# A change to a kernel

A Trainium2 kernel in raw Bass. Each change is traced through the code before it is run; then its result is given, and at the end why.

## The inputs

From the reference program:

~~~python
D_MODEL = 1024
BATCH = 1
SEQ = 256
DEPTH = 2
N_MIXERS = 2
N_HEADS = 16
HEAD_DIM = D_MODEL // N_HEADS
BLOCK_Q = 128
POOL_WINDOWS = (2, 4, 8, 16)
N_POOL_GROUPS = len(POOL_WINDOWS)
POOL_GROUP = D_MODEL // N_POOL_GROUPS
D_FF = 2816
PLE_DIM = 256
EPS = 1e-6
CHUNK = 64
Q_BLOCK = 128
ROPE_THETA = 10000.0
LN_EPS = 1e-5
RMS_EPS = 1e-6
DN_ALPHA = (2 * DEPTH) ** 0.25
DN_BETA = (8 * DEPTH) ** -0.25
N_MLA = (DEPTH + 1) // 2
N_DSA = DEPTH // 2
MLA_HEADS = 8
MLA_NOPE = 128
MLA_ROPE = 64
MLA_V = 128
MLA_Q_RANK = 384
MLA_KV_RANK = 256
MLA_IN = MLA_Q_RANK + MLA_KV_RANK + MLA_ROPE
DSA_HEADS = 8
DSA_HEAD_DIM = D_MODEL // DSA_HEADS
IDX_HEADS = 8
IDX_DIM = 64
DSA_TOPK_MAX = 256
DSA_HD = DSA_HEADS * DSA_HEAD_DIM
DSA_IN = 3 * DSA_HD + IDX_HEADS * IDX_DIM + IDX_DIM + IDX_HEADS
PEER_HEADS = 8
PEER_NKEYS = 128
PEER_EXPERTS = PEER_NKEYS * PEER_NKEYS
PEER_QDIM = 256
PEER_TOPK = 16
PEER_TOK_BLOCK = 128
_drawn_inputs = setup_inputs
def setup_inputs(seed=0):
    out = dict(first_inputs(seed))
    for name, value in second_inputs(seed + 1).items():
        if name != "x":
            out[name + "_2"] = value
    return out
def setup_inputs(seed=0):
    import zlib
    import numpy as np
    out = dict(_drawn_inputs(seed))
    spreads = {}
    factors = {'q_norm': 3.008,
     'k_norm': 3.19,
     'norm_ple': 3.528,
     'mla_q_norm_2': 8.0,
     'mla_kv_norm_2': 8.0}
    for name, (base, spread) in spreads.items():
        noise = np.random.default_rng([zlib.crc32(name.encode()), seed]).standard_normal(out[name].shape)
        drawn = base * np.exp(spread * noise) if base else spread * noise
        out[name] = __import__('jax').numpy.asarray(drawn.astype(out[name].dtype))
    for name, factor in factors.items():
        out[name] = (out[name] * factor).astype(out[name].dtype)
    return out
~~~

## The kernel

This version passes the check below. Parts that the changes do not touch are left out, as marked.

~~~python
import numpy as np
from contextlib import ExitStack, contextmanager
import concourse.bass as bass
from concourse import mybir
F32 = mybir.dt.float32
F32R = mybir.dt.float32r
U32 = mybir.dt.uint32
ALU = mybir.AluOpType
ACT = mybir.ActivationFunctionType
AX_X = mybir.AxisListType.X
P = 128
D = 1024
T = 256
TB = T // P
HALVES = 2
PARTS = TB * HALVES
KD = D // P
DEPTH = 2
D_FF = 2816
FC = D_FF // P
HEADS, HD = 16, 64
WINDOWS = (2, 4, 8, 16)
EPS, LN_EPS = 1e-6, 1e-5
ALPHA = (2 * DEPTH) ** 0.25
Q_RANK, KV_RANK, ROPE = 384, 256, 64
H2 = 8
IDX = 64
KEEP = min(256, T // 4)
NK = 128
K16 = 16
UNIT = 1024
RAW, SPLIT = 6, 4
PAIR = 384
NEG = -1e30
# ... lines 35 to 40 stand in the diff
G_LN = G_NORM + 8 * KD
N_CONST = G_LN + 2 * DEPTH * 2 * KD
ARENA = NK * T
A_Q, A_K, A_V, A_QT, A_KT = 0, 2048, 4096, 6144, 8192
A_STAY, A_LOGW = 10240, 16384
A_LN, A_SOFT = 22528, 25600
A_STICKC, A_TERMS = 27136, 27776
A_FFN = 24576
A_XN, A_SQ = 28672, 30720
A_POOLC, A_SCALE = 10240, 12288
M_C, M_QR, M_ROT, M_QRT, M_KRD, M_KRT, M_RA, M_RB, M_SM, M_PT, M_ROPE = (
    0, 2048, 3072, 10240, 11264, 11520, 12288, 13312, 16384, 19456, 27136)
S_I, S_IROT, S_IT, S_KID, S_KIT, S_RA, S_RB, S_SM, S_PT, S_QROT, S_KROT, S_IDX, S_ROPE, S_RELU, S_W, S_SEL = (
    12288, 13568, 10240, 11264, 11520, 14592, 16640, 18688, 21760, 24832, 18688, 26880, 27648, 30720,
    31488, 32256)
E_Q, E_SK, E_S = 0, 4096, 28672
X_P0, X_P1, X_CA, X_CB, X_I1, X_I2, X_G = 0, 256, 512, 768, 1024, 1280, 1536
STICK_COLS, ROPE_COLS = PAIR + 2 * P, 768
def unit_plan():
    ffn = 3 * FC
    plan = []
    for i in range(DEPTH):
        plan += [("ffn", ffn)]
        plan += [("qkv", 3 * KD), ("wo", KD)] if i == 0 else [("pool", KD), ("grp", 2)]
        plan += [("ffn", ffn), ("gate", KD), ("ple", 3)]
    plan += [("mla_in", KD), ("mla_qr", 2), ("mla_qn", 3), ("mla_kn", 2), ("mla_v", 2), ("mla_o", KD)]
    plan += [("peer_q", 16), ("down", NK), ("up", NK)]
    plan += [("dsa_in", 4 * KD), ("dsa_o", KD)]
    plan += [("peer_q", 16), ("down", NK), ("up", NK)]
    return plan
SPREAD = 8
PAIRS = 3
POOL_HOT, ACT_HOT = 2, 2
TOPK_STEPS = 14
KEPT_MLA = 3 + 1 + 1
N_UNITS = sum(n for _, n in unit_plan()) + SPLIT
N_UNITS += N_UNITS % RAW
def unit_at(name, n):
    at = 0
    for part, count in unit_plan():
        if part == name:
            if n == 0:
                return at
            n -= 1
        at += count
    raise ValueError(name)
DOWN_1, UP_1 = unit_at("down", 1), unit_at("up", 1)
QUERY_1 = unit_at("peer_q", 1)
FFN_AT = [unit_at("ffn", n) for n in range(2 * DEPTH)]
FFN_HEAD, FFN_TURNS = 4, 3 * (FC - 2)
def source(u):
    for at in FFN_AT:
        if at + FFN_HEAD <= u < at + FFN_HEAD + FFN_TURNS:
            return u - 2 if (u - at - FFN_HEAD) % 3 == 2 else u + 1
    return u
RELAY_IN, RELAY_OUT = 6, 6
A_RELAY_IN, A_RELAY_OUT = 0, 6144
RELAY_PLAN = [2] + [2, 1] * 10 + [0]
PER_FFN = sum(RELAY_PLAN)
ITEMS = TB * H2
PICKS = ITEMS * K16
ROW_RING, DIAG_RING, GROUP = 9, 8, 2
COPIES_MLA, COPIES_UP = 16, 96
FIRST_SLOT, FIRST_PIECES, PAIRED = 1, (4, 3, 2), 35
def topk_plan():
    pieces = [(j, 0) for j in range(9)]
    for n in range(1, ITEMS):
        pieces += [(j, n) for j in range(3)]
        if n > 1:
            pieces += [(7, n - 1), (8, n - 1)]
        pieces += [(j, n) for j in range(3, 7)]
    pieces += [(7, ITEMS - 1), (8, ITEMS - 1)]
    plan = [[] for _ in range(FIRST_SLOT)]
    at = 0
    while at < len(pieces):
        u = len(plan) - FIRST_SLOT
        n = FIRST_PIECES[u] if u < len(FIRST_PIECES) else 2 if at < PAIRED else 1
        plan.append(pieces[at:at + n])
        at += n
    return plan + [[]] * (2 * H2 + NK - len(plan))
# ... lines 121 to 127 left out
GROUPS = [range(p, p + GROUP) for p in range(0, PICKS - SINGLES, GROUP)] + [range(p, p + 1)
                                                                              for p in range(PICKS - SINGLES, PICKS)]
PAIRED_GROUPS = (PICKS - SINGLES) // GROUP
# ... lines 131 to 134 left out
        self.eng, self.at, self.step, self.i = eng, dict(start), {}, None
# ... lines 136 to 138 left out
    def after(self, sem, n=1):
        self.at[sem.name] = self.at.get(sem.name, 0) + n
# ... lines 141 to 154 left out
def program(nc, stream, x_in_dram, consts, stickc, poolc, scalec, ropec, lnc, subkeys, out):
    with ExitStack() as ctx:
# ... lines 157 to 161 left out
        second_hot = ctx.enter_context(nc.sbuf_tensor("second_hot", [P, HOT, 4, NK], F32))
        raw = ctx.enter_context(nc.sbuf_tensor("raw", [P, RAW, UNIT], F32))
        split_room = ctx.enter_context(nc.sbuf_tensor("split_room", [P, SPLIT, UNIT], F32))
        def in_place(name, shape, offset):
            return nc.alloc_sbuf_tensor_at(name, shape, F32R, offset=offset)
        act_both = in_place("act_both", [P, 2, KD, T], hots_at)
        act_hi, act_lo = act_both[:, 0], act_both[:, 1]
        w_lo = in_place("w_lo", [P, RAW, UNIT], raw_at)
        w_hi = in_place("w_hi", [P, SPLIT, UNIT], raw_at + 4 * RAW * UNIT)
        h_hi = in_place("h_hi", [P, 2, T], base + 4 * (A_FFN + 4 * T))
        h_lo = in_place("h_lo", [P, 2, T], base + 4 * (A_FFN + 6 * T))
        def sb(name, shape, dt=F32):
            return ctx.enter_context(nc.sbuf_tensor(name, shape, dt))
        def sem(name):
            return ctx.enter_context(nc.semaphore(name))
        x = sb("x", [P, TB, D])
        cst = sb("cst", [P, N_CONST])
        zero = sb("zero", [1, P], F32R)
        small = sb("small", [P, 96])
        stats = sb("stats", [P, 48])
        pad = sb("pad", [P, 2048])
        hot = sb("hot", [P, 4, T])
        rank = sb("rank", [P, 112])
        rank_u = sb("rank_u", [P, 80], U32)
        ps = ctx.enter_context(nc.psum_tensor("ps", [P, 8, 512], F32))
        landed = [sem(f"landed{s}") for s in range(RAW)]
        hi_done = sem("hi_done")
        lo_done = sem("lo_done")
        unit_used = sem("unit_used")
        x_in = [sem(f"x_in{b}") for b in range(TB)]
        consts_in, stick_in, pool_in, rope_in, ln_in, subkeys_in = (
            sem(n) for n in ("consts_in", "stick_in", "pool_in", "rope_in", "ln_in", "subkeys_in"))
        first_ln_in = sem("first_ln_in")
        act_step = sem("act_step")
        sigma_ready = sem("sigma_ready")
        dve_step = sem("dve_step")
        x_ready = sem("x_ready")
        stat_ready = sem("stat_ready")
        mean_ready = sem("mean_ready")
        part_done = sem("part_done")
        var_ready = sem("var_ready")
        rstd_ready = sem("rstd_ready")
        scale_ready = sem("scale_ready")
        rows_ready = sem("rows_ready")
        turned = sem("turned")
        turned_hi = sem("turned_hi")
        act_ready = sem("act_ready")
        turned_kept = sem("turned_kept")
        acc_kept = sem("acc_kept")
        low_kept = sem("low_kept")
        sum_ready = sem("sum_ready")
        silu_done = sem("silu_done")
        h_ready = sem("h_ready")
        h_hi_ready = sem("h_hi_ready")
        h_lo_ready = sem("h_lo_ready")
        z_done = sem("z_done")
        ln_done = sem("ln_done")
        terms_ready = sem("terms_ready")
        size_done = sem("size_done")
        stay_ready = sem("stay_ready")
        c_done = sem("c_done")
        w_exp = sem("w_exp")
        o_done = sem("o_done")
        o_hi = sem("o_hi")
        i_done = sem("i_done")
        relu_done = sem("relu_done")
        relu_used = sem("relu_used")
        s_done = sem("s_done")
        s_used = sem("s_used")
        max_ready = sem("max_ready")
        e_done = sem("e_done")
        p_ready = sem("p_ready")
        p_turned = sem("p_turned")
        p_kept = sem("p_kept")
        scores_done = sem("scores_done")
        work_kept = sem("work_kept")
        scores_taken = sem("scores_taken")
        best_ready = sem("best_ready")
        gates_exp = sem("gates_exp")
        eh_hi = sem("eh_hi")
# ... lines 242 to 248 stand in the diff
        out_done = sem("out_done")
        relay_in = [sem(f"relay_in{s}") for s in range(RELAY_IN)]
        relay_out = [sem(f"relay_out{s}") for s in range(RELAY_OUT)]
        relay_turned = sem("relay_turned")
        query_kept = sem("query_kept")
        score_kept = sem("score_kept")
        index_ready = sem("index_ready")
        row_in = [sem(f"row_in{s}") for s in range(ROW_RING)]
        up_copied = [sem(f"up_copied{s}") for s in range(2)]
        dot_done = sem("dot_done")
        gelu_done = sem("gelu_done")
        weight_ready = sem("weight_ready")
        diag_ready = sem("diag_ready")
        up_used = sem("up_used")
        x_turned = sem("x_turned")
        query_in = [sem(f"query_in{u}") for u in range(2 * H2)]
        ident = cst[:, IDENT:IDENT + P]
        iota = cst[:, IOTA:IOTA + P]
        def area(at, n):
            return arena[:, at:at + n]
        def tok(at, n):
            return area(at, TB * n).rearrange("p (b n) -> p b n", b=TB)
        def blk(at, n, w=T):
            return area(at, n * w).rearrange("p (k t) -> p k t", k=n)
        def acc(s, n=D):
            return ps[:, 4 * s:4 * s + 4, :].rearrange("p (b h) c -> p b (h c)", b=TB)[:, :, 0:n]
        sq = tok(A_SQ, D)
        xT = blk(A_XN, KD)
        q_tok, k_tok, v_tok = tok(A_Q, D), tok(A_K, D), tok(A_V, D)
        qT, kT = blk(A_QT, KD), blk(A_KT, KD)
        silu, prod = blk(A_FFN, 2), blk(A_FFN + 2 * T, 2)
        gate_up_sum, gate_up_low = blk(A_FFN + 8 * T, 2, 2 * T), blk(A_FFN + 12 * T, 2, 2 * T)
        def two(a):
            return a.rearrange("p (n t) -> p n t", n=2)
        keep = arena[:, :].rearrange("p (c t) -> p c t", t=T)
        stay, logw = blk(A_STAY, HEADS, PAIR), blk(A_LOGW, HEADS, PAIR)
        sigma = tok(A_Q, D)
        ln_g, ln_b = pad[:, 0:D], pad[:, D:2 * D]
        N_PAIRS = HEADS // 2
        stick_ring = blk(A_LN, 8, PAIR)
        neg_tri, neg_ones = area(A_TERMS, P), area(A_TERMS + P, P)
        neg_mask = area(A_TERMS + 2 * P, P)
        def logit(p):
            r = 2 * (p % 4)
            return ps[:, r:r + 2, 0:PAIR]
        def mixed(p):
            r = 2 * (p % 4)
            return ps[:, r:r + 2, PAIR:PAIR + P]
        def sizes(p):
            return stick_ring[:, 2 * (p % 4):2 * (p % 4) + 2, :]
        QUERY_SLOTS = RAW + SPLIT + 2
        query_x = first_hot.rearrange("p s n k -> p (s n k)").rearrange("p (k t) -> p k t", t=T)
        query_room = second_hot.rearrange("p s n k -> p (s n k)")
        def query_unit(u):
            s = u % QUERY_SLOTS
            if s < RAW:
                return raw[:, (QUERY_1 + s) % RAW, :]
            if s < RAW + SPLIT:
                return split_room[:, s - RAW, :]
            at = UNIT * (s - RAW - SPLIT)
            return query_room[:, at:at + UNIT]
        near = pad[:, 0:HOT * 4 * NK].rearrange("p (s n) -> p s n", n=NK)
        gate_cells = nc.dram_tensor("gate_cells", [NK * NK * T, 1], F32)
        token = sb("token", [P, TB])
        cell, experts = hot[:, 0, :].bitcast(U32), hot[:, 1, :]
        both_rows = nc.dram_tensor("both_rows", [NK * NK, 2 * D], F32)
        index = area(E_INDEX, PICKS).bitcast(U32)
        dots, gelus, gates, weights = (hot[:, n, :] for n in range(4))
        diags, row = blk(E_DIAG, DIAG_RING, NK), blk(E_ROWS, ROW_RING, 2 * D)
        def half(h):
            return slice(D // HALVES * h, D // HALVES * h + D // HALVES)
        def column(n):
            return PICKS // TB * (n % TB) + K16 * (n // TB)
        def item_units(n):
            u = Q_EARLY + n
            return [] if n % 2 or u >= 2 * H2 else [v for v in (u, u + 1) if v < 2 * H2]
        block = ctx.enter_context(nc.Block())
        @block.sync
        def _(sp):
            for b in range(TB):
                sp.dma_start(x[:, b, :], x_in_dram[P * b:P * b + P, :]).then_inc(x_in[b], 16)
            sp.dma_start(cst[:, :], consts).then_inc(consts_in, 16)
            for u in range(RAW):
                sp.dma_start(raw[:, u, :], stream[source(u)]).then_inc(landed[u], 16)
            def feed(first, end):
                turns = (end - first) // RAW
                if turns:
                    with sp.Fori(0, turns) as i:
                        for u in range(first, first + RAW):
                            sp.wait_ge(unit_used, i * RAW + (u - RAW + 1))
                            sp.dma_start(raw[:, u % RAW, :], stream[i * RAW + source(u)]).then_inc(landed[u % RAW], 16)
                for u in range(first + RAW * turns, end):
                    sp.wait_ge(unit_used, u - RAW + 1)
                    sp.dma_start(raw[:, u % RAW, :], stream[source(u)]).then_inc(landed[u % RAW], 16)
            at = RAW
            for f in FFN_AT:
                if at < f + FFN_HEAD:
                    feed(at, f + FFN_HEAD)
                    at = f + FFN_HEAD
                feed(at, f + FFN_HEAD + FFN_TURNS)
                at = f + FFN_HEAD + FFN_TURNS
            feed(at, QUERY_1)
            for u in range(2 * H2):
                if u < RAW:
                    sp.wait_ge(unit_used, QUERY_1 + u - RAW + 1)
                elif u < QUERY_SLOTS:
                    sp.wait_ge(unit_used, QUERY_1)
                else:
                    sp.wait_ge(unit_used, QUERY_1 + u - QUERY_SLOTS + 1)
                sp.dma_start(query_unit(u), stream[QUERY_1 + u]).then_inc(query_in[u], 16)
            sp.wait_ge(x_ready, PARTS * 4 * DEPTH + TB * 2 * DEPTH)
            sp.dma_start(out.rearrange("(b p) d -> p b d", b=TB), x[:, :, :]).then_inc(out_done, 16)
            sp.wait_ge(out_done, 16)
        @block.gpsimd
        def _(pool):
            t = Tally(pool)
            pool.wait_ge(consts_in, 16)
            def power(src, dst, n, ready=rstd_ready):
                pool.wait_ge(var_ready, t.after(var_ready))
                pool.tensor_tensor(small[:, dst:dst + n], small[:, src:src + n],
                                   cst[:, HALF:HALF + 1].broadcast_to([P, n]), ALU.pow).then_inc(ready, 1)
            def norm(ready=rstd_ready):
                for b in range(TB):
                    power(b, 16 + b, 1, ready)
            def x_changed(n=PARTS):
                pool.wait_ge(x_ready, t.after(x_ready, n))
            def relay(f):
                first = f * PER_FFN
                def load(n):
                    s = (first + n) % RELAY_IN
                    if n >= RELAY_IN:
                        pool.wait_ge(relay_turned, first + n - RELAY_IN + 1)
                    pool.dma_start(area(A_RELAY_IN + UNIT * s, UNIT),
                                   stream[DOWN_1 + first + n]).then_inc(relay_in[s], 16)
                for n in range(RELAY_IN):
                    load(n)
                for n in range(PER_FFN):
                    s = (first + n) % RELAY_OUT
                    pool.wait_ge(relay_turned, first + n + 1)
                    for a in range(4):
                        rows = both_rows[P * (first + n):P * (first + n) + P, T * a:T * a + T]
                        pool.dma_start(rows.rearrange("(c r) k -> r c k", r=32),
                                       arena[32 * a:32 * a + 32, A_RELAY_OUT + UNIT * s:A_RELAY_OUT + UNIT * s + UNIT]
                                       .rearrange("r (c k) -> r c k", c=4)).then_inc(relay_out[s], 16)
                    if n + RELAY_IN < PER_FFN:
                        load(n + RELAY_IN)
            def relayed(f):
                for s in range(RELAY_OUT):
                    pool.wait_ge(relay_out[s], 64 * len(range(s, (f + 1) * PER_FFN, RELAY_OUT)))
            def blank():
                pool.wait_ge(blank_ready, 1)
                cells = gate_cells.rearrange("(n p f) o -> n p (f o)", p=P, f=4 * T)
                for n in range(NK * NK * T // (P * 4 * T)):
                    pool.dma_start(cells[n], hot[:, :, :].rearrange("p n t -> p (n t)")).then_inc(blanked, 16)
            def scatter_gates():
# ... lines 404 to 419 stand in the diff
                    pool.dma_start(hot[:, c % GATE_RING, :], rows[c]).then_inc(gates_in[c % GATE_RING], 16)
                    copy_up(copies[len(copies) * c // NK:len(copies) * (c + 1) // NK])
                    if c == NK // 2:
                        x_changed(TB)
                        pool.dma_start(pad[:, :], lnc[1]).then_inc(ln_in, 16)
            def copy_up(units):
                for n in units:
                    if n >= 2:
                        pool.wait_ge(up_copied[n % 2], 16 * (n // 2))
                    pool.dma_start(both_rows[P * n:P * n + P, D:2 * D], stream[UP_1 + n]).then_inc(up_copied[n % 2], 16)
            def gather():
                for s in range(2):
                    pool.wait_ge(up_copied[s], 16 * NK // 2)
                for n in range(ITEMS):
                    pool.wait_ge(index_ready, n + 1)
                    for k in range(K16):
                        p = K16 * n + k
                        if p >= ROW_RING:
                            pool.wait_ge(up_used, p - ROW_RING + 1)
                        at = bass.IndirectOffsetOnAxis(ap=index[:, p:p + 1], axis=0)
                        pool.indirect_dma_start(row[:, p % ROW_RING, :], None, both_rows[:, :],
                                                at).then_inc(row_in[p % ROW_RING], 16)
            for i in range(DEPTH):
                norm()
                relay(2 * i)
                x_changed()
                norm(scale_ready)
                relayed(2 * i)
                if i == 0:
                    pool.dma_start(area(A_STICKC, STICK_COLS), stickc).then_inc(stick_in, 16)
                else:
                    pool.dma_start(area(A_POOLC, 2048), poolc).then_inc(pool_in, 16)
                    pool.dma_start(area(A_SCALE, D), scalec).then_inc(pool_in, 16)
                if i == 0:
                    power(32, 64, 32)
                    power(32, 64, 32)
                    blank()
                x_changed()
                norm()
                relay(2 * i + 1)
                x_changed()
                norm(scale_ready)
                relayed(2 * i + 1)
                x_changed()
            for i in range(DEPTH):
                at = M_ROPE if i == 0 else S_ROPE
                pool.dma_start(area(at, ROPE_COLS), ropec).then_inc(rope_in, 16)
                if i == 1:
                    pool.dma_start(pad[:, :], lnc[2 * i]).then_inc(ln_in, 16)
                if i == 0:
                    power(0, 16, 4)
                    copy_up(range(COPIES_MLA))
                else:
                    copy_up(range(COPIES_MLA + COPIES_UP, NK))
                norm()
                pool.dma_start(area(E_SK, 2048), subkeys[i]).then_inc(subkeys_in, 16)
                if i == 1:
                    t.skip(x_ready, TB)
                if i == 1:
                    gather()
                    pool.dma_start(pad[:, :], lnc[2 * i + 1]).then_inc(ln_in, 16)
                    norm()
                    x_changed(TB)
                    continue
                scatter_gates()
                load_gates(range(COPIES_MLA, COPIES_MLA + COPIES_UP))
                norm()
                x_changed(TB)
        @block.scalar
        def _(act):
            t = Tally(act, {unit_used.name: -SPLIT})
            units = [0]
            def step(ins):
                ins.then_inc(act_step, 1)
                act.wait_ge(act_step, t.after(act_step))
            def split(n=1):
                for _ in range(n):
                    u = units[0]
                    units[0] += 1
                    act.wait_ge(landed[u % RAW], t.after(landed[u % RAW], 16))
# ... lines 500 to 634 left out
            def exp_gates(n, at):
                act.wait_ge(best_ready, t.after(best_ready))
                e = gates[:, at:at + K16]
# ... lines 638 to 645 left out
            def gathered():
# ... lines 647 to 652 left out
                def diagonals(g):
                    act.wait_ge(weight_ready, g + 1)
                    for p in GROUPS[g]:
                        if p >= DIAG_RING:
                            act.wait_ge(up_used, p - DIAG_RING + 1)
                        act.activation(diags[:, p % DIAG_RING, :], ident, ACT.Copy,
                                       scale=weights[:, p:p + 1]).then_inc(diag_ready, 1)
# ... lines 660 to 664 left out
                for n in range(ITEMS):
                    units = item_units(n)
                    for g in range(K16 // GROUP):
                        pair = K16 // GROUP * n + g
# ... lines 669 to 672 left out
                        if g == (2 if n else 3) and n + 1 < ITEMS:
                            exp_gates(n + 1, K16 * (n + 1))
# ... lines 675 to 717 left out
            for i in range(DEPTH):
# ... lines 719 to 804 left out
                for u in range(2 * H2):
# ... lines 806 to 811 left out
                    if u in EXP_AT:
                        exp_gates(EXP_AT[u], column(EXP_AT[u]))
                keep_scores(H2 - 1)
                for c in range(NK):
# ... lines 816 to 824 left out
                    if u in EXP_AT:
                        exp_gates(EXP_AT[u], column(EXP_AT[u]))
# ... lines 827 to 838 left out
        def _(dve):
# ... lines 840 to 1056 left out
            def layer_norm(rows=False, pending=1):
                if rows:
                    dve.wait_ge(up_used, PICKS)
# ... lines 1060 to 1116 left out
            for i in range(DEPTH):
# ... lines 1118 to 1220 left out
                def scratch(n):
                    room = area(E_ROWS + 2 * D * (ROW_RING - 1), 2 * D) if (i, n) == (1, 0) else pad
                    return (room[:, X_P1:X_P1 + T], room[:, X_CA:X_CA + T], room[:, X_CB:X_CB + T],
                            room[:, X_P0:X_P0 + 2 * T].rearrange("p (k a) -> p k a", a=K16),
                            room[:, X_I1:X_I1 + 2 * K16])
                val, best, idx_f, ab_f = rank[:, 0:32], rank[:, 32:48], rank[:, 48:80], rank[:, 80:112]
                idx_u, pos, ab_u = rank_u[:, 0:32], rank_u[:, 32:48], rank_u[:, 48:80]
                grid = lambda a: a.rearrange("p (a b) -> p a b", a=K16)
                row16 = lambda a: a.unsqueeze(1).broadcast_to([P, K16, K16])
                col16 = lambda a: a.unsqueeze(2).broadcast_to([P, K16, K16])
                i16 = cst[:, IOTA:IOTA + K16]
                def scores_of(n):
                    return area(E_S + T * n, T)
                def picks_of(n):
                    at = K16 * n if i == 1 else column(n)
                    return slice(at, at + K16)
# ... lines 1237 to 1280 left out
                def decode(n):
                    _, _, _, eq, key = scratch(n)
                    step(dve.tensor_tensor(eq, i16.unsqueeze(1).broadcast_to([P, 2 * K16, K16]),
                                           ab_f.unsqueeze(2).broadcast_to([P, 2 * K16, K16]), ALU.is_equal))
                    for f in range(2):
                        half = eq[:, K16 * f:K16 * f + K16, :]
                        ins = dve.tensor_tensor(half, half, row16(idx_f[:, K16 * f:K16 * f + K16]), ALU.mult)
# ... lines 1288 to 1291 left out
                    if i == 1:
                        dve.scalar_tensor_tensor(index[:, c], key[:, K16:2 * K16], float(NK), key[:, 0:K16],
                                                 ALU.mult, ALU.add).then_inc(index_ready, 1)
                    else:
                        step(dve.scalar_tensor_tensor(experts[:, c], key[:, K16:2 * K16], float(NK), key[:, 0:K16],
# ... lines 1297 to 1303 left out
                def merge(n, half):
                    mine, h, b = picks_of(n), n // TB, n % TB
                    first = slice(column(b), column(b) + K16 * h)
                    sums = pad[:, X_G:X_G + K16]
                    for lo in (0, 4) if h else ():
                        if h > 4:
                            for k in range(8 * half + lo, 8 * half + lo + 4):
                                k_ = mine.start + k
                                ins = dve.scalar_tensor_tensor(
                                    pad[:, X_CA:X_CA + K16 * h], experts[:, first], experts[:, k_:k_ + 1],
                                    gates[:, first], ALU.is_equal, ALU.mult, accum_out=sums[:, k:k + 1])
                                step(ins)
                        else:
                            at = mine.start + 8 * half + lo
                            same = pad[:, X_CA:X_CA + 4 * K16 * h].rearrange("p (k e) -> p k e", k=4)
                            old = lambda a: a[:, first].unsqueeze(1).broadcast_to([P, 4, K16 * h])
                            new = experts[:, at:at + 4].unsqueeze(2).broadcast_to([P, 4, K16 * h])
# ... lines 1321 to 1323 left out
                    if half and h:
                        dve.tensor_tensor(weights[:, mine], gates[:, mine], sums, ALU.add).then_inc(value_ready, 1)
                    elif half:
                        dve.tensor_copy(weights[:, mine], gates[:, mine]).then_inc(value_ready, 1)
# ... lines 1328 to 1333 left out
                def rows_gathered():
                    def weigh(g):
                        dve.wait_ge(gelu_done, g + 1)
                        c = slice(GROUPS[g][0], GROUPS[g][-1] + 1)
                        dve.tensor_tensor(weights[:, c], gelus[:, c], gates[:, c], ALU.mult).then_inc(weight_ready, 1)
# ... lines 1339 to 1352 left out
                    for n in range(ITEMS):
                        for k in range(K16):
                            p = K16 * n + k
# ... lines 1356 to 1360 left out
                            elif n and k in (0, 2, 4) and n + 1 < ITEMS:
                                chain[4 + k // 2](n + 1)
                            elif k in (8, 10, 12, 14) and n + 2 < ITEMS:
                                chain[k // 2 - 4](n + 2)
                            if p < PICKS - SINGLES:
                                if p % GROUP == GROUP - 1 and p >= GROUP:
                                    weigh(p // GROUP - 1)
                            else:
                                g = PAIRED_GROUPS + p - (PICKS - SINGLES)
# ... lines 1370 to 1409 left out
        def _(pe):
# ... lines 1411 to 1647 left out
            for i in range(DEPTH):
# ... lines 1649 to 1767 left out
                def rows_gathered():
                    def use_rows(g):
                        for p in GROUPS[g]:
                            n = p // K16
                            pe.wait_ge(diag_ready, p + 1)
                            pe.wait_ge(row_in[p % ROW_RING], 16 * (p // ROW_RING + 1))
                            for half in range(2):
                                ins = pe.matmul(ps[:, 2 * (n % 2) + half, :], diags[:, p % DIAG_RING, :],
                                                row[:, p % ROW_RING, D + 512 * half:D + 512 * half + 512],
                                                start=n < 2 and p % K16 == 0,
                                                stop=n >= ITEMS - 2 and p % K16 == K16 - 1)
# ... lines 1779 to 1783 left out
                    for n in range(ITEMS):
                        units = item_units(n)
                        for g in range(K16 // GROUP):
                            pair = K16 // GROUP * n + g - 1
# ... lines 1788 to 1926 left out
    for at, dim in ((0, ROPE), (512, P)):
# ... lines 1928 to 1963 left out
~~~

## The check

Each version is built for the chip and then run in the instruction-level simulator with its race detector on. The run must end, and the outputs must be finite and agree with the reference within bounds. A version can fail by a data race, a semaphore race, a deadlock, NaN or inf, wrong values, a read of memory that it has not written, or a refusal by the build. The simulator fills memory that was never written with NaN and refuses most reads of bytes that still belong to an earlier tile. The race detector takes semaphore waits and drains, with what follows from them, as order. Queue order serves between TensorE's matmuls and transposes, except in the row-tile case below; on another engine it does not order a compute instruction's write after an earlier compute instruction's read, whatever the distance. It also counts as data races, when nothing orders them, two engines on one PSUM bank and 32-partition quadrant, reads included; two matmuls from different row tiles of one tiling mode into one bank and quadrant; and two Pool instructions in which different Q7 cores both read or both write the same 16 partitions, the cores being counted from each operand's start partition. A wait on an engine's compute instruction covers its earlier compute instructions. Most reads of SBUF or PSUM bytes last written under another tensor's name are refused, padding included.

## Change 1, to the kernel above

~~~diff
--- before.py
+++ after.py
@@ -35,6 +35,7 @@
 TAKEN = -3e38
 TURN = 12
 RING = 6
+AFOOT = 4
 HOT = 4
 IDENT, IOTA, HALF, ONE, QG, KG, G_MLA = 0, 128, 256, 257, 258, 259, 260
 G_NORM = 265
@@ -242,7 +243,7 @@
         blank_ready = sem("blank_ready")
         blanked = sem("blanked")
         value_ready = sem("value_ready")
-        scattered = [sem(f"scattered{b}") for b in range(TB)]
+        scattered = [sem(f"scattered{a}") for a in range(AFOOT)]
         gates_in = [sem(f"gates_in{s}") for s in range(GATE_RING)]
         weighted = sem("weighted")
         eh_ready = sem("eh_ready")
@@ -404,16 +405,16 @@
                 pool.wait_ge(blanked, NK * NK * T // (P * 4 * T) * 16)
                 for n in range(ITEMS):
                     pool.wait_ge(value_ready, n + 1)
-                    if n >= TB:
-                        pool.wait_ge(scattered[n % TB], 16 * K16 * (n // TB))
                     for k in range(K16):
-                        q = column(n) + k
+                        at, q = K16 * n + k, column(n) + k
+                        if at >= AFOOT:
+                            pool.wait_ge(scattered[at % AFOOT], 16 * (at // AFOOT))
                         pool.indirect_dma_start(gate_cells[:, :], bass.IndirectOffsetOnAxis(ap=cell[:, q:q + 1], axis=0),
-                                                weights[:, q:q + 1], None).then_inc(scattered[n % TB], 16)
+                                                weights[:, q:q + 1], None).then_inc(scattered[at % AFOOT], 16)
             def load_gates(copies):
                 rows = gate_cells.rearrange("(c i t) o -> c i (t o)", c=NK, i=NK)
-                for b in range(TB):
-                    pool.wait_ge(scattered[b], 16 * PICKS // TB)
+                for a in range(AFOOT):
+                    pool.wait_ge(scattered[a], 16 * len(range(a, PICKS, AFOOT)))
                 for c in range(NK):
                     if c >= GATE_RING:
                         pool.wait_ge(weighted, c - GATE_RING + 1)
~~~

### Trace

1. The diff, hunk by hunk.
 - Hunk 1 adds the module constant `AFOOT = 4` beside `RING` and `HOT`.
 - Hunk 2 changes the list `scattered` from TB = 2 semaphores to 4.
 - Hunk 3, first half, is in `scatter_gates` on the Pool queue. It removes the per-item wait `scattered[n % TB], 16 * K16 * (n // TB)` and adds a per-DMA wait and increment on `scattered[at % AFOOT]`, with `at = K16 * n + k`. The DMAs read `cell` and `weights` columns of `hot` and write the DRAM tensor `gate_cells`.
 - Hunk 3, second half, changes the head of `load_gates`: four waits of `16 * len(range(a, PICKS, AFOOT))` replace two of `16 * PICKS // TB`.

2. Names. `AFOOT` stands at module level before `program`. `at` is assigned inside `scatter_gates`, so it is local to that function and does not disturb `at = M_ROPE if i == 0 else S_ROPE` in the enclosing Pool body. `q = column(n) + k` keeps its value. In the old code `column(n)` is `128 * (n % 2) + 16 * (n // 2)`; n = 3 gives 144, so item 3 covers columns 144 to 159. The operands of each DMA are unchanged and so are their shapes: [P, 1] source, [P, 1] offsets, row axis 0. Nothing new needs an engine or memory check.

3. Semaphore count. Do two more semaphores fit? The printed list adds up to about 126 before the change with a gate ring near 4, and about 128 after. The Trainium skill gives 256 hardware semaphores per core, of which some are reserved, and the growth of two is small against that.

4. Per-semaphore counts in `scatter_gates`. ITEMS = 2 * 8 = 16 and PICKS = 16 * 16 = 256.
 - n = 0, k = 0..3: at = 0..3, no wait, one DMA on each of semaphores 0..3.
 - at = 4: waits `scattered[0] >= 16 * 1`, which only DMA 0 can supply. DMA 4 then brings it to 32.
 - at = 130 (n = 8, k = 2): semaphore 2, waits for 16 * 32 = 512. DMAs 2, 6, ..., 126 are 32 DMAs, giving exactly 512.
 - at = 255: semaphore 3, waits for 16 * 63 = 1008. DMAs 3, ..., 251 are 63 DMAs.
 
 Could a later DMA's partial increments meet such a wait? The skill's DMA page warns that two DMAs in flight sharing a semaphore make intermediate counts ambiguous. Here the next DMA on a semaphore is issued only after the wait for all its predecessors on that semaphore, so at most one is in flight per semaphore. The wait value is the full count.

5. The final waits. `len(range(a, 256, 4))` is 64 for each a in 0..3, hence 1024. The increments on each are 64 * 16 = 1024. No wait exceeds what is supplied, and none leaves a DMA uncovered: 4 * 64 = 256 DMAs.

6. The removed wait: what did it guard? Items n and n - 2 belong to the same token block, for different heads. The same expert may be picked by both, giving the same row of `gate_cells`. `merge` compares `experts[:, first]` with the new picks and adds the earlier gates, so the later write must land last. The old wait held item n until all 16 DMAs of item n - 2 had landed. Is that order still there?
 - For item 2, the first DMA is at = 32. Its wait is on semaphore 0 for 16 * 8 = 128, so DMAs 0, 4, ..., 28 have landed.
 - The Pool queue met earlier waits too: at = 31 waited for DMA 27, at = 30 for 26, at = 29 for 25. So every DMA up to 28 has landed when 32 is issued.
 - The last DMA of item 0 is 15, well within that.
 - In general DMA 16n is issued after all DMAs up to 16n - 4 have landed, and item n - 2 ends at 16n - 17.
 
 The rewrite of a repeated cell therefore follows its predecessor by completion semaphores, not merely by queue order.

7. DMAs that remain unordered: up to four consecutive ones. Within one item they carry different picks of one token, which are different experts and so different cells; each partition is a different token. Across an item boundary, for example at = 14, 15 (item 0) and 16, 17 (item 1), the two token blocks differ, so the cells differ. The old code permitted up to 32 in flight over the same two relations; every pair now concurrent (at most 3 apart) was concurrent there as well. No new overlapping pair appears.

8. First write against the blank: `pool.wait_ge(blanked, ...)` still precedes the loop, with 16 per blanking DMA. Reads of `weights` and `cell` still sit behind `pool.wait_ge(value_ready, n + 1)`, which stays at the head of each item. DVE increments it on the instruction that writes `weights[:, mine]`, and a wait on it covers DVE's earlier instructions.

9. After the scatters: `load_gates` overwrites `hot[:, c % GATE_RING, :]`, which holds `cell` and `weights`, and reads `gate_cells`. All 256 scatters must have finished reading and writing. The four waits of step 5 precede the first `dma_start` in program order on the same Pool sequencer, so each source read and cell write is complete.

10. Progress. Each new wait depends only on an already issued DMA, and DMAs do not wait on anything else. DVE's `value_ready` chain has no printed dependence on `scattered`. Could a left-out line on another engine use `scattered[b]`? The printed lines have only the uses in the diff, and the deciding text elsewhere is omitted; nothing printed points to such a use. The only cost visible is a shorter window of scatters in flight.

11. Weighing. No count, order or operand fault was found. The riskiest new access is the scatter of item n onto a cell that item n - 2 wrote; it is closed by `pool.wait_ge(scattered[at % AFOOT], 16 * (at // AFOOT))`, which has all DMAs up to at - 4 landed. The forecast is that the version passes.

Verdict before the run: it passes the check (chance of passing: 93 in 100).

### Result

The version passed the check. It also gave the right result on a Trainium2 chip.

## Why change 1 passed

A near version failed with a semaphore race:

~~~text
SemaphoreRace: Pool (I-1704) waits for semaphore $168 scattered0 >= 16, which can be met by Pool (I-1692) (incremented it to 16) and also by Pool (I-1701) (incremented it to 64): on hardware the wait may pass after either.
~~~

From that version to this one:

~~~diff
--- before.py
+++ after.py
@@ -244,5 +244,5 @@
         blanked = sem("blanked")
         value_ready = sem("value_ready")
-        scattered = [sem(f"scattered{b}") for b in range(TB)]
+        scattered = [sem(f"scattered{a}") for a in range(AFOOT)]
         gates_in = [sem(f"gates_in{s}") for s in range(GATE_RING)]
         weighted = sem("weighted")
@@ -406,18 +406,14 @@
                 for n in range(ITEMS):
                     pool.wait_ge(value_ready, n + 1)
-                    if n >= TB:
-                        pool.wait_ge(scattered[n % TB], 16 * K16 * (n // TB))
                     for k in range(K16):
-                        if n and k < AFOOT:
-                            pool.wait_ge(scattered[(n - 1) % TB], 16 * (K16 * ((n - 1) // TB) + K16 - AFOOT + k + 1))
-                        elif k >= AFOOT:
-                            pool.wait_ge(scattered[n % TB], 16 * (K16 * (n // TB) + k - AFOOT + 1))
-                        q = column(n) + k
+                        at, q = K16 * n + k, column(n) + k
+                        if at >= AFOOT:
+                            pool.wait_ge(scattered[at % AFOOT], 16 * (at // AFOOT))
                         pool.indirect_dma_start(gate_cells[:, :], bass.IndirectOffsetOnAxis(ap=cell[:, q:q + 1], axis=0),
-                                                weights[:, q:q + 1], None).then_inc(scattered[n % TB], 16)
+                                                weights[:, q:q + 1], None).then_inc(scattered[at % AFOOT], 16)
             def load_gates(copies):
                 rows = gate_cells.rearrange("(c i t) o -> c i (t o)", c=NK, i=NK)
-                for b in range(TB):
-                    pool.wait_ge(scattered[b], 16 * PICKS // TB)
+                for a in range(AFOOT):
+                    pool.wait_ge(scattered[a], 16 * len(range(a, PICKS, AFOOT)))
                 for c in range(NK):
                     if c >= GATE_RING:
~~~

The version holds because no scatter semaphore ever has two DMAs in flight. The place where it could most easily break is the wait inside the item loop: `pool.wait_ge(scattered[at % AFOOT], 16 * (at // AFOOT))`. Before DMA `at` is issued, this asks for the full count of all earlier DMAs on that same semaphore, so only one set of completions can meet it.

The near version kept one semaphore per token block with up to four DMAs on it. For n = 0, k = 4 it waited for `16 * (K16 * (n // TB) + k - AFOOT + 1)` = 16 on `scattered0`. By then DMAs k = 0 to 3 had been issued, for a total of 64. The message names that wait: 16, met by the DMA that made it 16 or by the one that made it 64. The Trainium skill's DMA page states the rule: the 16 engines finish independently, so a count of 16 may be made of parts of several DMAs. It calls for one semaphore per in-flight slot.

The per-item wait that the change removes guarded a rewrite of a cell by a later head. DMA 16n is issued only when all DMAs up to 16n - 4 have landed, and item n - 2 ends at 16n - 17, so that order stays. `load_gates` waits for 64 * 16 = 1024 on each semaphore.

The trace in hindsight. Step 4 decided it: "at most one is in flight per semaphore", with the counts 16, 512 and 1008, which recount correctly. Step 6 closed the removed wait and step 5 the final 1024. The total of about 126 semaphores in step 3 rests on a `GATE_RING` of 4, whose value is left out. Step 7's distinct cells within an item rest on the left-out decoding lines, and step 10 leaves other uses of `scattered` open. The pass shows that none of these broke the build or the run in the simulator, and the right result on the chip supports them there.

To carry over. When a change limits how many DMAs are in flight, check that every increment which a wait does not count is ordered after that wait or after the increments it counts, so that the wait can be met only by the full count of the DMAs it names; a semaphore of its own for each DMA in flight is one way. Then check that the new waits still order whatever a removed wait ordered.
